# A change to a kernel

A Trainium2 kernel in Tile for eight cores. Each change is traced through the code before it is run; then its result is given, and at the end why.

## The inputs

From the reference program:

~~~python
D_MODEL = 1024
BATCH = 1
SEQ = 128
DEPTH = 2
DEC_BATCH = 1
DEC_SEQ = 512
PAST_LEN = 128
GRID_W = 64
HEAD_DIM = 64
N_HEADS = 8
N_KV_HEADS = 2
GROUP = N_HEADS // N_KV_HEADS
ATTN_W = N_HEADS * HEAD_DIM
KV_W = N_KV_HEADS * HEAD_DIM
WINDOW = 128
BLOCK = 128
HY_W = 512
FILT_EMB = 33
FILT_BANDS = (FILT_EMB - 1) // 2
FILT_HIDDEN = 64
D_FF = 2816
CONV_W = 3
ROPE_BASE = 10000.0
LN_EPS = 1e-5
DEEPNORM_ALPHA = (2 * DEPTH) ** 0.25
DEEPNORM_BETA = (8 * DEPTH) ** -0.25
IN_COLS = ATTN_W + 2 * KV_W + 3 * HY_W + 2 * D_MODEL
SPLITS = [ATTN_W, ATTN_W + KV_W, ATTN_W + 2 * KV_W, ATTN_W + 2 * KV_W + 3 * HY_W,
          ATTN_W + 2 * KV_W + 3 * HY_W + D_MODEL]
kernel_name = 'hybrid_dit_swa_hyena_deepnorm_step'
~~~

The reference program's inputs, by name, type and shape, before any split over the cores:

~~~text
x_prompt: bfloat16 [1, 128, 1024]
x_sample: bfloat16 [1, 512, 1024]
cache_k: bfloat16 [1, 2, 128, 2, 64]
cache_v: bfloat16 [1, 2, 128, 2, 64]
c: bfloat16 [1, 1024]
c_ctx: bfloat16 [1024]
w_ada: bfloat16 [2, 1024, 6144]
b_ada: bfloat16 [2, 6144]
w_in: bfloat16 [2, 1024, 4352]
attn_sink: bfloat16 [2, 8]
hy_conv_w: bfloat16 [2, 3, 1536]
hy_conv_b: bfloat16 [2, 1536]
filt_w1: bfloat16 [2, 33, 64]
filt_b1: bfloat16 [2, 64]
filt_freq1: bfloat16 [2, 64]
filt_w2: bfloat16 [2, 64, 64]
filt_b2: bfloat16 [2, 64]
filt_freq2: bfloat16 [2, 64]
filt_w3: bfloat16 [2, 64, 1024]
hy_bias: bfloat16 [2, 512]
w_pa: bfloat16 [2, 512, 1024]
w_pb: bfloat16 [2, 512, 1024]
w_out: bfloat16 [2, 1024, 1024]
ln1_g: bfloat16 [2, 1024]
ln1_b: bfloat16 [2, 1024]
w_up: bfloat16 [2, 1024, 5632]
ffn_conv_w: bfloat16 [2, 3, 2816]
ffn_conv_b: bfloat16 [2, 2816]
w_down: bfloat16 [2, 2816, 1024]
ln2_g: bfloat16 [2, 1024]
ln2_b: bfloat16 [2, 1024]
~~~

## The kernel

This version passes the check below. Parts that the changes do not touch are left out, as marked.

~~~python
import math
import numpy as np
import concourse.bass as bass
from concourse import mybir
BF = mybir.dt.bfloat16
F32 = mybir.dt.float32
I32 = mybir.dt.int32
AF = mybir.ActivationFunctionType
OP = mybir.AluOpType
AX = mybir.AxisListType
import ml_dtypes
BF_NP = ml_dtypes.bfloat16
# ... lines 13 to 37 left out
def _tables():
# ... lines 39 to 70 left out
    C, S = dft(512)
# ... lines 72 to 101 left out
def segs(c0, c1):
    out = []
    if c0 < 128:
        out.append((c0, min(c1, 128), 1))
    if c1 > 128:
        out.append((max(c0, 128), c1, 0))
# ... lines 108 to 110 left out
def lntiles(c0, c1):
    t = list(range(c0, c1 - 127, 128))
    if t[-1] + 128 < c1:
        t.append(c1 - 128)
    return t
def kernel(tc, ins, outs):
# ... lines 117 to 120 left out
    mm_ = nc.tensor.matmul
    V = nc.vector
    S = nc.scalar
# ... lines 124 to 126 left out
    with es:
        P1 = es.enter_context(tc.sbuf_pool(name="p1", bufs=1))
        P2 = es.enter_context(tc.sbuf_pool(name="p2", bufs=2))
        PW = es.enter_context(tc.sbuf_pool(name="pw", bufs=1))
        PA = es.enter_context(tc.sbuf_pool(name="pa", bufs=2))
        PS = es.enter_context(tc.psum_pool(name="ps", bufs=1))
        def psum(tag, dt=F32, w=512):
            return PS.tile([128, w], dt, name="ps_" + tag, tag="ps", bufs=8)
# ... lines 135 to 140 left out
        def loads_after(inst):
            gate_on[0] = inst
# ... lines 143 to 151 left out
        def load_ada(l, s):
            t = PA.tile([128, 8, 128], BF, name="ada", tag="ada")
            dma(t[:], ins["w_ada"][l].rearrange("(k p) n -> p k n", p=128)[:, :, bass.ds(pid * 128 + s * 1024, 128)])
            ada_t[l, s] = t
        load_ada(0, 1)
        load_ada(0, 0)
# ... lines 158 to 199 left out
        for l in range(2):
# ... lines 201 to 203 left out
            fw.append((w1b, w2b, w3))
        def load_filt(l):
            w1b, w2b, w3 = fw[l]
            dma(w1b[:], ins["filt_w1"][l])
            for h in (0, 64):
                dma(w2b[h:h + 64], ins["filt_w2"][l])
                dma(w3[h:h + 64], ins["filt_w3"][l].rearrange("k (d c) -> k d c", d=2)[:, :, bass.ds(pid * 64, 64)])
# ... lines 211 to 229 left out
        tp = psum("sm", BF, 1024)
# ... lines 231 to 235 left out
        V.tensor_tensor(out=cT[:, 2:4, :], in0=cF[:], in1=cT[:, 0:2, :], op=OP.subtract)
        vt = P1.tile([128, 72], F32, name="vt")
        vta = P1.tile([128, 12], F32, name="vta")
        tp = psum("sm", BF, 1024)
# ... lines 240 to 242 left out
        def vec_filt():
            tp = psum("sm", BF, 1024)
            nc.tensor.transpose(tp[:, 0:8], vbf[:], ident[0:8, 0:8])
            V.tensor_copy(vtf[:], tp[:, 0:8])
        def vec_a():
            tp = psum("sm", BF, 1024)
# ... lines 249 to 252 left out
        def vec_b():
            tp = psum("sm", BF, 1024)
# ... lines 255 to 260 left out
        def ada_chunk(l, s):
            ps = psum("sm")
            for k in range(8):
                mm_(ps[:, 0:4], ada_t[l, s][:, k, :], cT[:, :, k], start=k == 0, stop=k == 7)
            b = vta[:, 2 * s + l:2 * s + l + 1]
            add, mul = (1.0, None) if s in (1, 4) else (0.0, 0.5 if s == 2 else None)
            lo = P2.tile([128, 2], F32, name="alo", tag="alo")
            V.tensor_scalar(out=lo[:], in0=ps[:, 2:4], scalar1=b, scalar2=add, op0=OP.add, op1=OP.add)
            V.tensor_tensor(out=modv[l][:, s, :], in0=ps[:, 0:2], in1=lo[:], op=OP.add)
# ... lines 270 to 272 left out
        def affine(l, which_ln, lm, ssc, ssh):
# ... lines 274 to 276 left out
            V.scalar_tensor_tensor(out=t[:, 1, :], in0=modv[lm][:, ssc, :], scalar=vcol(b, l), in1=modv[lm][:, ssh, :],
                                   op0=OP.mult, op1=OP.add)
# ... lines 279 to 284 left out
            gather(eab[l, which_ln][:], o[:])
        crt = {}
        def corr(l, which_ln, W, nc_):
            h = nc_ // 2
            cp = P1.tile([4, nc_], BF, name=f"crp{l}{which_ln}", tag="crp")
            cs = P1.tile([4, nc_], BF, name=f"crs{l}{which_ln}", tag="crs")
            E = eab[l, which_ln]
            for q in range(2):
                ps = psum("at")
                for k in range(8):
                    mm_(ps[0:40, :h], E[:, k, :], W[:, k, q * h:(q + 1) * h], start=k == 0, stop=k == 7)
                S.copy(cp[:, q * h:(q + 1) * h], ps[0:4, :h])
                V.tensor_copy(cs[:, q * h:(q + 1) * h], ps[32:36, :h])
            crt[l, which_ln] = (cs, cp)
        def corr_mm(ps, p, key, o, c0, c1):
            sg = segs(c0, c1)
            for i, (s0, s1, w) in enumerate(sg):
                mm_(ps[0:p, s0 - c0:s1 - c0], crt[key][w][:, o:o + p], lnr["rw"][c0][:, s0 - c0:s1 - c0], start=False, stop=True, skip_group_check=True)
# ... lines 303 to 305 left out
        ax = P2.tile([128, 640], F32, name="ax", tag="ax")
        xp = psum("mm", BF, 1024)
# ... lines 308 to 311 left out
        h_sb = P2.tile([128, 640], BF, name="h", tag="h")
        for c0, c1, w in segs(0, 640):
            V.tensor_scalar(out=h_sb[:, c0:c1], in0=xp[:, c0:c1], scalar1=modv[0][:, 1, w:w + 1],
                            scalar2=modv[0][:, 0, w:w + 1], op0=OP.mult, op1=OP.add)
        hmod = S.mul(ax[:], xp[:, 0:640], ALPHA)
        load_filt(0)
# ... lines 318 to 320 left out
        e2 = P1.tile([128, 8, 640], BF, name="e2")
# ... lines 322 to 324 left out
        est = [[P1.tile([128, 8, 10], F32, name=f"est{a}{b}") for b in range(2)] for a in range(2)]
# ... lines 326 to 328 left out
        def gather(dst, src, pattern="R p f -> S p R f", mode="repeat"):
            cc, sems = cc_box
            s = sems.pop(0)
            inc = cc.remote_dma_broadcast_einops(dst, src, remote_sem=s, **{mode: pattern})
            cc.wait_inc(s, inc, acquire=[dst])
# ... lines 334 to 343 left out
        def filt_prep(l):
            w1b, w2b, w3 = fw[l]
            w1f = P1.tile([33, 64], F32, name=f"w1f{l}", tag="w1f")
            V.tensor_copy(w1f[:], w1b[:])
            w2f = P1.tile([128, 64], F32, name=f"w2f{l}", tag="w2f")
            V.tensor_copy(w2f[:], w2b[:])
            fq = P1.tile([128, 4], F32, name=f"fq{l}", tag="fq")
            for a in range(2):
                V.tensor_scalar(out=fq[:, 2 * a:2 * a + 1], in0=vtf[:, 2 + 4 * a + l:3 + 4 * a + l], scalar1=1.0 / (2 * math.pi),
                                scalar2=None, op0=OP.mult)
                V.tensor_tensor(out=fq[:, 2 * a + 1:2 * a + 2], in0=fq[:, 2 * a:2 * a + 1], in1=vtf[:, 4 * a + l:4 * a + l + 1],
                                op=OP.mult)
            fst[l] = (w1f, w2f, fq)
        def filt_mlp(l, a):
            w1f, w2f, fq = fst[l][0:3]
            M = 1.5 * 2.0 ** 23
            ps = psum("mm")
            for h in range(2):
                if a == 0:
                    mm_(ps[h * 64:(h + 1) * 64, 0:384], w1f[:], cst["feats"][:, h * 384:(h + 1) * 384], start=True, stop=True)
                else:
                    mm_(ps[h * 64:(h + 1) * 64, 0:384], w2f[h * 64:(h + 1) * 64, :], fst[l][3][h * 64:(h + 1) * 64, :], start=True, stop=True)
            u = P2.tile([128, 512], F32, name="fu", tag="t1", bufs=3)
            V.tensor_scalar(out=u[:, :384], in0=ps[:, :384], scalar1=fq[:, 2 * a:2 * a + 1],
                            scalar2=fq[:, 2 * a + 1:2 * a + 2], op0=OP.mult, op1=OP.add)
            rn = P2.tile([128, 512], F32, name="frn", tag="t2", bufs=1)
            V.tensor_scalar(out=rn[:, :384], in0=u[:, :384], scalar1=M, scalar2=None, op0=OP.add)
            V.scalar_tensor_tensor(out=u[:, :384], in0=rn[:, :384], scalar=-M, in1=u[:, :384], op0=OP.add, op1=OP.subtract)
            h = P1.tile([128, 384], F32 if a == 0 else BF, name=f"fh{a}", tag="u2" if a == 0 else "fh1")
            S.activation(h[:], u[:, :384], AF.Sin, scale=-2 * math.pi)
            fst[l] = fst[l] + (h,)
        def filt_w3(l):
            h2 = fst[l][4]
            hw = P1.tile([128, 5, 128], F32, name="fhw", tag="pt")
            psA = psum("mm")
            psB = psum("mm")
            w3v = fw[l][2][:].rearrange("k d c -> k (d c)")
            for q in range(5):
                h, c = divmod(q * 128, 384)
                o = psB[:, c:c + 128] if h else psA[:, c:c + 128]
                mm_(o, h2[h * 64:(h + 1) * 64, c:c + 128], w3v[h * 64:(h + 1) * 64], start=True, stop=True)
            wv = cst["win"]
            V.tensor_tensor(out=hw[:, 0:3, :], in0=psA[:, 0:384].rearrange("p (a b) -> p a b", a=3), in1=wv[:, 0:3, :], op=OP.mult)
            V.tensor_tensor(out=hw[:, 3:5, :], in0=psB[:, 0:256].rearrange("p (a b) -> p a b", a=2), in1=wv[:, 3:5, :], op=OP.mult)
            for i in (0, 1):
                V.tensor_tensor(out=hw[0:1, i, 0:64], in0=hw[0:1, i, 0:64], in1=hyb[:, l, :], op=OP.add)
            hsd = P1.tile([128, 2, 5, 64], BF, name="fhsd", tag="fhsd")
            V.tensor_tensor(out=hsd[:, 0], in0=hw[:, :, 0:64], in1=hw[:, :, 64:128], op=OP.add)
            V.tensor_tensor(out=hsd[:, 1], in0=hw[:, :, 64:128], in1=hw[:, :, 0:64], op=OP.subtract)
            fst[l] = hsd
        def filt_dft(l):
            hsd = fst[l]
            ps = psum("mm")
            D = cst["dft"]
            for cs in range(2):
                for j in range(4):
                    o = cs * 256 + j * 64
                    for i in range(4):
                        mm_(ps[:, o:o + 64], D[:, cs, i, j * 128:(j + 1) * 128], hsd[:, cs, 1 + i, :], start=i == 0, stop=i == 3)
# ... lines 403 to 406 left out
            ps = psum("mm")
            Dp = cst["dftp"]
            for cs in range(2):
                mm_(ps[:, cs * 64:cs * 64 + 64], Dp[:, cs, :], hsd[:, cs, 0, :], start=True, stop=True)
# ... lines 411 to 420 left out
        def ctx_fin(l, t):
            ck, cv = t
            ps = psum("sm", BF, 1024)
            nc.tensor.transpose(ps[0:64, 0:128], ck[:], ident[:])
            ckT = P1.tile([64, 128], BF, name=f"ckT{l}")
            V.tensor_copy(ckT[:], ps[0:64, 0:128])
            return ckT, cv
        def load_pab(l):
            t = PW.tile([128, 8, 128], BF, name="wpab", tag="wpab")
            dma(t[0:64], ins["w_pa"][l].rearrange("(k p) n -> p k n", p=64))
            dma(t[64:128], ins["w_pb"][l].rearrange("(k p) n -> p k n", p=64))
            t2 = PW.tile([128, 8, 128], BF, name="wout", tag="wout")
            dma(t2[:], ins["w_out"][l].rearrange("(k p) n -> p k n", p=128))
            return t, t2
        def load_up(l):
            t = PW.tile([128, 8, 704], BF, name="wup", tag="wup")
# ... lines 437 to 446 stand in the diff
            return sq
        def ln_stats(yf, parts, eslot):
            ps = psum("at")
            tl = [(t, sq, c0) for sq, c0, c1 in parts for t in lntiles(c0, c1)]
            m = len(tl)
            for i, (t, sq, c0) in enumerate(tl):
                mm_(ps[:, i:i + 1], yf[:, t:t + 128], onesdf[:], start=True, stop=True)
            for i, (t, sq, c0) in enumerate(tl):
                mm_(ps[:, m + i:m + i + 1], sq[:, t - c0:t - c0 + 128], onesd[:], start=True, stop=True)
            st = P2.tile([128, 10], F32, name="st", tag="st")
            S.copy(st[:, 0:2 * m], ps[:, 0:2 * m])
            gather(eslot[:, :, 0:2 * m], st[:, 0:2 * m])
# ... lines 459 to 465 stand in the diff
            sc = P2.tile([128, 5, 4], BF, name="lsc", tag="lsc")
            V.scalar_tensor_tensor(out=sqm, in0=mu, scalar=-1.0, in1=mu, op0=OP.mult, op1=OP.mult)
            V.tensor_copy(sc[:, 0:m, 0], mu)
            V.tensor_tensor(out=ve, in0=sqm, in1=sm[:, m:2 * m], op=OP.add)
            V.tensor_scalar(out=ve, in0=ve, scalar1=0.0, scalar2=EPS, op0=OP.max, op1=OP.add)
            wi = P2.tile([128, 5], I32, name="lwi", tag="lwi")
            V.tensor_scalar(out=wi[:, 0:m], in0=ve.bitcast(I32), scalar1=1, scalar2=None, op0=OP.logical_shift_right)
            V.tensor_scalar(out=y0.bitcast(I32), in0=wi[:, 0:m], scalar1=-1.0, scalar2=float(0x5F3759DF), op0=OP.mult, op1=OP.add)
            V.tensor_tensor(out=q, in0=y0, in1=y0, op=OP.mult)
            V.tensor_scalar(out=ys, in0=y0, scalar1=0.375, scalar2=None, op0=OP.mult)
            V.tensor_tensor(out=w1, in0=q, in1=ve, op=OP.mult)
            V.scalar_tensor_tensor(out=q, in0=w1, scalar=-10.0 / 3.0, in1=w1, op0=OP.add, op1=OP.mult)
            V.scalar_tensor_tensor(out=r, in0=q, scalar=5.0, in1=ys, op0=OP.add, op1=OP.mult)
            V.tensor_copy(sc[:, 0:m, 2], r)
            V.tensor_tensor(out=sc[:, 0:m, 1], in0=ve, in1=r, op=OP.mult)
            V.tensor_tensor(out=sc[:, 0:m, 3], in0=r, in1=sc[:, 0:m, 2], op=OP.subtract)
            return sc
        def ln_rows(sc, ranges):
# ... lines 484 to 486 left out
            pt = psum("at", BF, 1024)
            for i, t in enumerate(tl):
                nc.tensor.transpose(pt[0:4, i * 128:(i + 1) * 128], sc[:, i, :], ident[:])
            rw = P2.tile([4, 640], BF, name="rw", tag="rw")
# ... lines 491 to 496 left out
        def ln_rows2(t):
            rw, c0, ranges = t
            for r0, r1 in ranges:
                pr = psum("at")
                mm_(pr[:, :r1 - r0], cst["sel"][:, 0, :], rw[:, r0 - c0:r1 - c0], start=True, stop=True)
                S.copy(rbc[:, r0:r1], pr[:, :r1 - r0])
                lnr["rw"][r0] = rw[:, r0 - c0:r1 - c0]
        def ln_apply(yf, c0, c1, eng=None):
            n = c1 - c0
            pm = psum("at")
            mm_(pm[:, :n], cst["sel"][:, 1, :], lnr["rw"][c0], start=True, stop=True)
            t1 = P2.tile([128, 512], F32, name="t1", tag="t1", bufs=3)
# ... lines 509 to 517 left out
        layer_w = {}
        marks = {}
        ipp = {}
        def ip_mm(l, ci, j, B):
            c0, c1 = DCH[ci]
            n = c1 - c0
            src = e1[l]
            W = win_t[l]
            ps = psum("mm")
            for k in range(8):
                i = mm_(ps[:, :n], W[:, k, j * 128:(j + 1) * 128], src[:, k, c0:c1], start=k == 0, stop=k == 7)
                marks.setdefault(("in", l), i)
                if j == 3:
                    marks.setdefault(("gate", l), i)
            ipp[ci, j] = ps
        def ip_ev(l, ci, j, B):
            c0, c1 = DCH[ci]
            n = c1 - c0
            ps = ipp[ci, j]
# ... lines 537 to 545 left out
            if j == 0:
                ev(B["kq"][:, c0:c1], 0, 128, c0, c1, 0)
                for s0, s1, w in segs(c0, c1):
# ... lines 549 to 553 left out
                    if l:
                        cr = P2.tile([128, 260], F32, name="cr", tag="cr", bufs=1)
                        nc.gpsimd.tensor_tensor(out=cr[:, :ns], in0=cos, in1=rbc[:, s0:s1], op=OP.mult)
                        cos = cr[:, :ns]
                    pr = psum("at")
                    mm_(pr[:, :ns], cst["rot"][:], B["kq"][:, s0:s1], start=True, stop=True)
                    ta = P2.tile([128, 512], F32, name="ra", tag="t1", bufs=3)
                    V.tensor_tensor(out=ta[:, :ns], in0=ps[:, s0 - c0:s1 - c0], in1=cos, op=OP.mult)
                    tb = P2.tile([128, 512], F32, name="rb", tag="t2", bufs=1)
                    V.tensor_tensor(out=tb[:, :ns], in0=pr[:, :ns], in1=cst["sin"][:, s0 - 128:s1 - 128], op=OP.mult)
                    V.tensor_tensor(out=B["k"][:, s0:s1], in0=ta[0:64, :ns], in1=tb[0:64, :ns], op=OP.add)
                    nc.gpsimd.tensor_tensor(out=B["q"][:, s0:s1], in0=ta[64:128, :ns], in1=tb[64:128, :ns], op=OP.add)
# ... lines 566 to 572 left out
            else:
                src = ps[:, :n]
                if l:
                    t = P2.tile([128, 512], F32, name="gt", tag="t1", bufs=3)
# ... lines 577 to 580 left out
        def ip(l, ci, j, B):
            ip_mm(l, ci, j, B)
            ip_ev(l, ci, j, B)
        cwt = [None, None]
        def conv_diags(l):
            t = P1.tile([128, 6, 128], BF, name="cw", tag="cw")
            for r in range(3):
                nc.gpsimd.tensor_scalar(out=t[:, r, :], in0=ident[:], scalar1=vcol(r, l), scalar2=None, op0=OP.mult)
                nc.gpsimd.tensor_scalar(out=t[0:64, 3 + r, 0:64], in0=ident[0:64, 0:64], scalar1=vcol(4 + r, l, 0, 64), scalar2=None, op0=OP.mult)
            cwt[l] = t
        def conv(l, B, c0, c1):
            n = c1 - c0
            t = cwt[l]
            p1 = psum("mm")
            p2 = psum("mm")
            for s0, s1, w in segs(c0, c1):
                a = zc(s0)
                m = s1 - s0
                for r in range(3):
                    mm_(p1[:, s0 - c0:s1 - c0], t[:, r, :], zb1[:, a + r - 1:a + r - 1 + m], start=r == 0, stop=r == 2)
                for r in range(3):
                    mm_(p2[0:64, s0 - c0:s1 - c0], t[0:64, 3 + r, 0:64], zb2[:, a + r - 1:a + r - 1 + m], start=r == 0, stop=r == 2)
            S.activation(B["xx"][:, c0:c1], p1[:, :n], AF.Identity, bias=vcol(3, l))
            V.scalar_tensor_tensor(out=B["uv"][0:64, c0:c1], in0=p2[0:64, :n], scalar=vcol(7, l, 0, 64), in1=B["xx"][0:64, c0:c1],
                                   op0=OP.add, op1=OP.mult)
        def uv_trans(l, B, b0, b1):
            tp = psum("at", BF, 1024)
# ... lines 608 to 612 left out
        def hy_dft(l, B, sample):
            nf = 4 if sample else 1
            wd = nf * 64
            ps = psum("at")
            for cs in range(2):
                for j in range(nf):
                    o = cs * wd + j * 64
                    for i in range(nf):
                        lhs = cst["dft"][:, cs, i, j * 128:(j + 1) * 128] if sample else cst["dftp"][:, cs, :]
                        mm_(ps[:, o:o + 64], lhs, B["uvT"][:, (1 if sample else 0) + i, 0:64], start=i == 0, stop=i == nf - 1)
            hst[sample] = ps
        def hy_prod(l, B, sample):
# ... lines 625 to 628 left out
            p1 = P2.tile([128, 512], F32, name="hp1", tag="t1", bufs=3)
            p2 = P2.tile([128, 512], F32, name="hp2", tag="t2", bufs=1)
# ... lines 631 to 633 left out
            V.tensor_tensor(out=yf[:, 0, :wd], in0=p1[:, :wd], in1=p1[:, wd:2 * wd], op=OP.add)
            V.tensor_tensor(out=yf[:, 1, :wd], in0=p2[:, wd:2 * wd], in1=p2[:, :wd], op=OP.subtract)
            hst[sample] = yf
        def hy_idft_mm(l, B, sample):
            nf = 4 if sample else 1
            n = 512 if sample else 128
            yf = hst[sample]
            py = psum("mm")
            for cs in range(2):
                for j in range(nf):
                    rhs = cst["idft"][:, cs, j, :] if sample else cst["dftp"][:, 2 + cs, :]
                    mm_(py[64:128, :n], yf[:, cs, j * 64:(j + 1) * 64], rhs, start=(cs == 0 and j == 0), stop=(cs == 1 and j == nf - 1))
            hst[sample] = py
        def hy_out(l, B, sample):
            n = 512 if sample else 128
            c0 = 128 if sample else 0
            py = hst[sample]
            V.tensor_tensor(out=B["ah"][64:128, c0:c0 + n], in0=B["xx"][64:128, c0:c0 + n], in1=py[64:128, :n], op=OP.mult)
        def att_scores(l, B, bs):
            ckT, cv = layer_w[l]["ctx"]
            st = []
            for b in bs:
                ps = psum("mm")
                if b < 0:
                    nk = 1
                    mm_(ps[:, 0:128], B["q"][:, 0:128], B["kq"][0:64, 0:128], start=True, stop=True)
                    vs = [B["uvT"][:, 0, 64:128]]
                else:
                    q = B["q"][:, 128 + b * 128:256 + b * 128]
                    lo, hi = max(b - 1, 0), min(b + 2, 4)
                    nk = 1 + hi - lo
                    first = True
                    if b > 0:
                        mm_(ps[:, 128:256], ident[:], cst["mask"][:, 0:128], start=True, stop=False, skip_group_check=True)
                        first = False
                    if b < 3:
                        mm_(ps[:, (nk - 1) * 128:nk * 128], ident[:], cst["mask"][:, 128:256], start=first, stop=False, skip_group_check=True)
                    mm_(ps[:, 0:128], q, ckT[:], start=False, stop=False, skip_group_check=True)
                    mm_(ps[:, 128:nk * 128], q, B["k"][:, 128 + lo * 128:128 + hi * 128], start=False, stop=True, skip_group_check=True)
# ... lines 673 to 679 stand in the diff
            for i, (b, ps, w, vs, _) in enumerate(st):
# ... lines 681 to 689 stand in the diff
            return sm
        def att_norm(st, sm):
            nb = len(st)
            V.tensor_tensor(out=sm[:, 4, 0:nb], in0=sm[:, 2, 0:nb], in1=sm[:, 3, 0:nb], op=OP.add)
            V.reciprocal(sm[:, 5, 0:nb], sm[:, 4, 0:nb])
            D = P2.tile([128, 2, 128], BF, name="ad", tag="ad")
# ... lines 696 to 703 stand in the diff
                for t in range(w // 128):
                    mm_(pt[:, t * 128:(t + 1) * 128], e[:, t * 128:(t + 1) * 128], D[:, i, :], start=True, stop=True)
                p = P2.tile([128, 512], BF, name="apt", tag="apt")
                if i == 0:
                    S.copy(p[:, :w], pt[:, :w])
# ... lines 709 to 718 stand in the diff
            tp = psum("sm", BF, 1024)
            nc.tensor.transpose(tp[:, 0:64], B["kq"][0:64, 0:128], ident[0:64, 0:64])
            kvt = P2.tile([128, 128], BF, name="kvt", tag="kvt")
            V.tensor_copy(kvt[:, 0:64], tp[:, 0:64])
            V.tensor_copy(kvt[:, 64:128], B["uvT"][:, 0, 64:128])
            B["kvt"] = kvt
        def kv_out(l, B):
            gather(ekv[:], B["kvt"][:])
            for r in (0, 4):
                nc.sync.dma_start(out=outs[2][0, l, :, r // 4, :], in_=ekv[:, r, 0:64])
                nc.sync.dma_start(out=outs[3][0, l, :, r // 4, :], in_=ekv[:, r, 64:128])
        def proj(l, B, ci):
            c0, c1 = UCH[ci]
            n = c1 - c0
            wpab, wout = layer_w[l]["pab"]
# ... lines 734 to 740 stand in the diff
            V.scalar_tensor_tensor(out=ta[:, :n], in0=B["g"][:, 0, c0:c1], scalar=1.0, in1=pa[:, :n], op0=OP.add, op1=OP.mult)
            V.scalar_tensor_tensor(out=tb[:, :n], in0=B["g"][:, 1, c0:c1], scalar=1.0, in1=pb[:, :n], op0=OP.add, op1=OP.mult)
            V.tensor_tensor(out=B["mg"][:, c0:c1], in0=ta[:, :n], in1=tb[:, :n], op=OP.add)
            gather(e3[:, :, c0:c1], B["mg"][:, c0:c1])
        def out_mm(l, B, ci):
            c0, c1 = UCH[ci]
            n = c1 - c0
            wpab, wout = layer_w[l]["pab"]
            po = psum("mm")
            for r in range(8):
                mm_(po[:, :n], wout[:, r, :], e3[:, r, c0:c1], start=r == 0, stop=r == 7)
            for s0, s1, w in segs(c0, c1):
                V.scalar_tensor_tensor(out=B["ax"][:, s0:s1], in0=po[:, s0 - c0:s1 - c0], scalar=modv[l][:, 2, w:w + 1],
                                       in1=B["ax"][:, s0:s1], op0=OP.mult, op1=OP.add)
            scale_a(B["ax"], c0, c1, ab[l, 1], B["h2"])
            gather(e4[:, :, c0:c1], B["h2"][:, c0:c1])
            return ln_sq(B["ax"], c0, c1), c0, c1
        def out_fin(l, B, ci):
            c0, c1 = UCH[ci]
            n = c1 - c0
            t1 = ln_apply(B["ax"], c0, c1, nc.gpsimd)
            S.activation(B["ax2"][:, c0:c1], t1[:, :n], AF.Identity, scale=agb[:, 0 + l:1 + l], bias=agb[:, 2 + l:3 + l])
        upp = {}
# ... lines 764 to 770 stand in the diff
                for k in range(8):
                    x = mm_(ps[0:p, :n], wup[:, k, w * 352 + i * 128:w * 352 + i * 128 + p], e4[:, k, c0:c1], start=k == 0, stop=k == 7)
                    marks.setdefault(("up", l), x)
                upp[ci, i, w] = ps
        cvs = {}
        def up_e1(l, B, ci, i):
            c0, c1 = UCH[ci]
            d0, d1 = DCH[ci]
            n = c1 - c0
            p = 128 if i < 2 else 96
            ps, pv = upp[ci, i, 0], upp[ci, i, 1]
# ... lines 782 to 786 left out
            val = B["val"][i]
            S.copy(val[0:p, c0:c1], pv[0:p, :n])
            cvt = P2.tile([128, 512], F32, name="cvt", tag="t1", bufs=3)
# ... lines 790 to 794 left out
            cvs[ci, i] = cvt
            nc.gpsimd.tensor_tensor(out=val[0:p, c0:c1], in0=val[0:p, c0:c1], in1=rbc[0:p, c0:c1], op=OP.mult)
        def up_e2(l, B, ci, i):
            d0, d1 = DCH[ci]
            p = 128 if i < 2 else 96
            cvt = cvs[ci, i]
            for s0, s1, w in segs(d0, d1):
# ... lines 802 to 804 left out
                V.scalar_tensor_tensor(out=o, in0=zg[i][0:p, a - 1:a - 1 + m], scalar=vcol(8 + 3 * i, l, 0, p), in1=o, op0=OP.mult, op1=OP.add)
                V.scalar_tensor_tensor(out=o, in0=zg[i][0:p, a + 1:a + 1 + m], scalar=vcol(10 + 3 * i, l, 0, p), in1=o, op0=OP.mult, op1=OP.add)
            ge = P2.tile([128, 384], BF, name="ge", tag="ge")
            S.activation(ge[0:p, :d1 - d0], cvt[0:p, :d1 - d0], AF.Gelu)
            cvs[ci, i] = ge
        def up_e3(l, B, ci, i):
            d0, d1 = DCH[ci]
            p = 128 if i < 2 else 96
            V.tensor_tensor(out=B["u2"][0:p, i, d0:d1], in0=cvs[ci, i][0:p, :d1 - d0], in1=B["val"][i][0:p, d0:d1], op=OP.mult)
# ... lines 814 to 820 stand in the diff
                    p = 128 if i < 2 else 96
                    mm_(ps[:, :n], wdn[0:p, i, d * 128:(d + 1) * 128], B["u2"][0:p, i, c0:c1], start=i == 0, stop=i == 2)
                if d % 2:
                    V.tensor_copy(B["pt"][:, d, c0:c1], ps[:, :n])
                else:
                    S.copy(B["pt"][:, d, c0:c1], ps[:, :n])
            if ds[-1] == 7:
                gather(e5[:, :, c0:c1], B["pt"][:, :, c0:c1], "R p S f -> S p R f", "rearrange")
        def post_mm(l, B, ci):
            c0, c1 = DCH[ci]
            n = c1 - c0
            ps = psum("mm")
            for r in range(8):
                mm_(ps[:, :n], ident[:], e5[:, r, c0:c1], start=r == 0, stop=r == 7)
            for s0, s1, w in segs(c0, c1):
                V.scalar_tensor_tensor(out=B["ax2"][:, s0:s1], in0=ps[:, s0 - c0:s1 - c0], scalar=modv[l][:, 5, w:w + 1],
                                       in1=B["ax2"][:, s0:s1], op0=OP.mult, op1=OP.add)
            if l == 0:
                scale_a(B["ax2"], c0, c1, ab[l, 2], B["hn"])
                gather(e1[1][:, :, c0:c1], B["hn"][:, c0:c1])
            postq[ci] = ln_sq(B["ax2"], c0, c1), c0, c1
        postq = {}
        def post_st(l, B, ci):
            ln_stats(B["ax2"], [postq[ci]], est[1][ci])
        def post_fin(l, B, ci, last):
            c0, c1 = DCH[ci]
# ... lines 847 to 850 left out
            else:
                o = B["fo"]
                V.tensor_scalar(out=o[:, c0:c1], in0=t1[:, :n], scalar1=vcol(22, l), scalar2=vcol(23, l), op0=OP.mult, op1=OP.add)
                i0 = (c0 + 127) // 128 if ci == 0 else DCH[0][1] // 128
                i1 = c1 // 128
                m = i1 - i0
                tp = psum("mm", BF, 1024)
                for i in range(m):
                    nc.tensor.transpose(tp[:, i * 128:(i + 1) * 128], o[:, (i0 + i) * 128:(i0 + i + 1) * 128], ident[:])
                ot = P2.tile([128, 4, 128], BF, name="ot", tag="ot", bufs=1)
                V.tensor_copy(ot[:, 0:m, :], tp[:, :m * 128].rearrange("p (a b) -> p a b", b=128))
                eo = e1[0][:].rearrange("p a b -> p (a b)").rearrange("p (i r d) -> p i r d", r=8, d=128)
                gather(eo[:, i0:i0 + m], ot[:, 0:m, :], "R p i d -> S p i R d")
# ... lines 864 to 866 left out
        def bufs_for(l, ax_t):
# ... lines 868 to 875 left out
            B["ah"] = P1.tile([128, 640], BF, name="ah", tag="ah")
            B["mg"] = P1.tile([128, 640], BF, name="mg", tag="kq")
            B["fo"] = P1.tile([128, 640], BF, name="fo", tag="kq")
            B["h2"] = P2.tile([128, 640], BF, name="h2", tag="h")
            B["hn"] = P2.tile([128, 640], BF, name="hn", tag="h")
            B["u2"] = P1.tile([128, 3, 640], BF, name="u2", tag="u2")
            B["val"] = [P1.tile([128, 640], BF, name=f"val{i}", tag=f"val{i}") for i in range(3)]
            B["pt"] = P1.tile([128, 8, 640], BF, name="pt", tag="pt")
            B["ax"] = ax_t
            B["ax2"] = P2.tile([128, 640], F32, name="ax2", tag="ax")
            if l == 0:
                B["axn"] = P2.tile([128, 640], F32, name="axn", tag="ax")
            return B
        def warm(n):
            ps = psum("at")
# ... lines 891 to 945 stand in the diff
            up_e1(l, B, 0, 0)
            up_mm(l, B, 0, 2)
            up_e1(l, B, 0, 1)
            up_e2(l, B, 0, 0)
            up_e1(l, B, 0, 2)
            up_mm(l, B, 1, 0)
            up_e2(l, B, 0, 1)
# ... lines 953 to 960 left out
            down(l, B, 0)
            out_fin(l, B, 0)
            up_mm(l, B, 1, 2)
            up_e2(l, B, 1, 1)
            up_e1(l, B, 1, 2)
            up_e3(l, B, 1, 0)
            out_fin(l, B, 1)
# ... lines 968 to 975 stand in the diff
            down(l, B, 1, range(4, 8))
        ET = mybir.EngineType
        order = es.enter_context(tc.manual_schedule(engines={ET.PE, ET.DVE, ET.Activation, ET.Pool, ET.SP}))
        with tc.collective(replica_groups=ALL, sems=24,
                           shared_outs=[t[:] for t in (e1[0], e1[1], e2, e3, e4, e5, ekv)] + [t[:] for a in est for t in a] + [t[:] for t in eab.values()]) as cc:
            cc_box[0] = cc
            cc_box[1] = list(cc.sems)
            for c0, c1 in DCH:
                gather(e1[0][:, :, c0:c1], h_sb[:, c0:c1])
            loads_after(hmod)
# ... lines 986 to 990 left out
            load_const("dft", [128, 2, 4, 512], tabs["dft"][:, :, :, :])
            ctx0 = load_ctx(0)
            load_const("dftp", [128, 4, 128], tabs["dftp"][:, :, :])
            load_const("mask", [128, 256], tabs["mask"][:, :])
            load_ada(0, 3)
            load_ada(0, 4)
            load_const("idft", [128, 2, 4, 512], tabs["idft"][:, :, :, :])
# ... lines 998 to 1010 stand in the diff
            ip(0, 1, 2, B0)
            ip(0, 1, 1, B0)
            conv(0, B0, 0, 382)
            conv(0, B0, 382, 640)
            filt_w3(0)
# ... lines 1016 to 1022 stand in the diff
            filt_dft(0)
            def f0c():
                vec_b()
# ... lines 1026 to 1060 stand in the diff
            corr(0, 2, win_t[1], 640)
            post_mm(0, B0, 1)
            rw = ln_rows(sc, DCH[0:1])
            ip_mm(1, 0, 2, B1)
            post_st(0, B0, 1)
            ln_rows2(rw)
            ip_ev(1, 0, 2, B1)
            ip(1, 0, 1, B1)
            ip_mm(1, 0, 0, B1)
# ... lines 1070 to 1085 stand in the diff
        with tc.collective(replica_groups=ALL, sems=24,
                           shared_outs=[t[:] for t in (e1[0], e2, e3, e4, e5, ekv)] + [t[:] for a in est for t in a]) as cc:
            cc_box[0] = cc
            cc_box[1] = list(cc.sems)
            def g1a():
                post_fin(0, B0, 0, False)
                post_fin(0, B0, 1, False)
            ip_mm(1, 1, 2, B1)
            ip_mm(1, 1, 1, B1)
            rw = ln_rows(scB, DCH[1:2])
            ip_mm(1, 1, 0, B1)
            ln_rows2(rw)
            ip_ev(1, 1, 2, B1)
            ip_ev(1, 1, 1, B1)
            uv_trans(1, B1, 0, 2)
            sp1 = att_scores(1, B1, [-1])
            conv(1, B1, 382, 640)
            ip_ev(1, 1, 0, B1)
# ... lines 1104 to 1110 stand in the diff
            ln_rows2(rw)
            post_st(1, B1, 1)
            post_fin(1, B1, 0, True)
            sc = ln_chain(3, est[1][1])
            rw = ln_rows(sc, DCH[1:2])
            ln_rows2(rw)
            post_fin(1, B1, 1, True)
~~~

## The check

Each version is built for the chip and then run in the instruction-level simulator with its race detector on. The run must end, and the outputs must be finite and agree with the reference within bounds. A version can fail by a data race, a semaphore race, a deadlock, NaN or inf, wrong values, a read of memory that it has not written, or a refusal by the build. The simulator fills memory that was never written with NaN and refuses most reads of bytes that still belong to an earlier tile. Tile gives a tile its slot at its first write; tiles of one tag take their slots in the order in which the code first writes them, while other ready work may be reordered; a deadlock over slots is found when the kernel is built.

## Change 1, to the kernel above

~~~diff
--- before.py
+++ after.py
@@ -437,10 +437,12 @@
             src = ins["w_up"][l].rearrange("(k p) n -> p k n", p=128)
             dma(t[:, :, 0:352], src[:, :, bass.ds(pid * 352, 352)])
             dma(t[:, :, 352:704], src[:, :, bass.ds(pid * 352 + 2816, 352)])
+            return t
+        def load_dn(l):
             t2 = PW.tile([128, 3, 1024], BF, name="wdn", tag="wdn")
             dma(t2[:, 0:2, :], ins["w_down"][l][0:256].rearrange("(k p) n -> p k n", p=128))
             dma(t2[0:96, 2, :], ins["w_down"][l][256:352])
-            return t, t2
+            return t2
         def ln_sq(yf, c0, c1):
             sq = P2.tile([128, 384], BF, name="sq", tag="sq")
             S.activation(sq[:, :c1 - c0], yf[:, c0:c1], AF.Square)
@@ -459,7 +461,7 @@
         lnr = {"rw": {}}
         def ln_chain(m, eslot):
             sm = P2.tile([128, 10], F32, name="lsm", tag="lsm")
-            V.tensor_reduce(out=sm[:, 0:2 * m], in_=eslot[:, :, 0:2 * m].rearrange("p r f -> p f r"), axis=AX.X, op=OP.add)
+            marks["chain"] = V.tensor_reduce(out=sm[:, 0:2 * m], in_=eslot[:, :, 0:2 * m].rearrange("p r f -> p f r"), axis=AX.X, op=OP.add)
             mu = sm[:, 0:m]
             w = P2.tile([128, 7, 5], F32, name="lw", tag="lw")
             sqm, ve, w1, y0, r, q, ys = (w[:, a, 0:m] for a in range(7))
@@ -673,7 +675,6 @@
                     vs = [cv[:]] + [B["uvT"][:, 1 + t, 64:128] for t in range(lo, hi)]
                 st.append([b, ps, nk * 128, vs, None])
             return st
-        aec = [0]
         def att_soft(l, st):
             nb = len(st)
             sm = P2.tile([128, 6, 4], F32, name="asm", tag="asm", bufs=4)
@@ -681,9 +682,11 @@
                 V.tensor_reduce(out=sm[:, 0, i:i + 1], in_=ps[:, :w], axis=AX.X, op=OP.max)
                 V.tensor_scalar(out=sm[:, 1, i:i + 1], in0=sm[:, 0, i:i + 1], scalar1=-0.125, scalar2=sinkf[:, l:l + 1], op0=OP.mult, op1=OP.min)
             for i, (b, ps, w, vs, _) in enumerate(st):
-                k = aec[0] % 4
-                e = P2.tile([128, 512], BF, name="ae", tag="h") if k == 3 else P1.tile([128, 512], BF, name="ae", tag=f"val{k}")
-                aec[0] += 1
+                k = b
+                if b < 0:
+                    e = P2.tile([128, 384], BF, name="ae", tag="ge")
+                else:
+                    e = P2.tile([128, 512], BF, name="ae", tag="h") if k == 3 else P1.tile([128, 512], BF, name="ae", tag=f"val{k}")
                 S.activation(e[:, :w], ps[:, :w], AF.Exp, scale=0.125, bias=sm[:, 1, i:i + 1], accum_out=sm[:, 2, i:i + 1])
                 st[i][4] = e
             S.activation(sm[:, 3, 0:nb], sm[:, 1, 0:nb], AF.Exp, bias=sinkp[:, l:l + 1])
@@ -696,8 +699,7 @@
             for i in range(nb):
                 V.tensor_scalar(out=D[:, i, :], in0=ident[:], scalar1=sm[:, 5, i:i + 1], scalar2=None, op0=OP.mult)
             return D
-        def att_pv(l, B, st, D):
-            po = psum("at")
+        def att_pt(st, D):
             pts = []
             for i, (b, ps, w, vs, e) in enumerate(st):
                 pt = psum("at")
@@ -709,10 +711,13 @@
                 else:
                     V.tensor_copy(p[:, :w], pt[:, :w])
                 pts.append(p)
+            return pts
+        def att_po(l, B, st, pts):
+            po = psum("at")
             for i, (b, ps, w, vs, e) in enumerate(st):
                 nk = w // 128
                 for t in range(nk):
-                    mm_(po[0:64, i * 128:(i + 1) * 128], vs[t], pts[i][:, t * 128:(t + 1) * 128], start=t == 0, stop=t == nk - 1)
+                    x = mm_(po[0:64, i * 128:(i + 1) * 128], vs[t], pts[i][:, t * 128:(t + 1) * 128], start=t == 0, stop=t == nk - 1)
             o = 128 + st[0][0] * 128
             V.tensor_copy(B["ah"][0:64, o:o + len(st) * 128], po[0:64, 0:len(st) * 128])
         def kv_prep(l, B):
@@ -734,7 +739,7 @@
             pa = psum("mm")
             pb = psum("mm")
             for r in range(8):
-                mm_(pa[:, :n], wpab[0:64, r, :], e2[0:64, r, c0:c1], start=r == 0, stop=r == 7)
+                marks["proj", l, ci] = mm_(pa[:, :n], wpab[0:64, r, :], e2[0:64, r, c0:c1], start=r == 0, stop=r == 7)
                 mm_(pb[:, :n], wpab[64:128, r, :], e2[64:128, r, c0:c1], start=r == 0, stop=r == 7)
             ta = P2.tile([128, 512], F32, name="ma", tag="t1", bufs=3)
             tb = P2.tile([128, 512], F32, name="mb", tag="t2", bufs=1)
@@ -764,7 +769,7 @@
         def up_mm(l, B, ci, i, which=(0, 1)):
             c0, c1 = UCH[ci]
             n = c1 - c0
-            wup, wdn = layer_w[l]["up"]
+            wup, wdn = layer_w[l]["up"], layer_w[l].get("dn")
             p = 128 if i < 2 else 96
             for w in which:
                 ps = psum("mm")
@@ -814,7 +819,7 @@
         def down(l, B, ci, ds=range(8)):
             c0, c1 = DCH[ci]
             n = c1 - c0
-            wup, wdn = layer_w[l]["up"]
+            wup, wdn = layer_w[l]["up"], layer_w[l].get("dn")
             for d in ds:
                 ps = psum("at")
                 for i in range(3):
@@ -891,55 +896,69 @@
             for i in range(n):
                 mm_(ps[:], ident[:], cst["dft"][:, 0, 0, :], start=True, stop=True)
         def front3(l, B, h, sp):
+            gi = iter([(0, 3), (0, 4)] if l == 0 else [])
+            gate = []
+            def g_mm():
+                for a in gi:
+                    ip_mm(l, a[0], a[1], B)
+                    gate.append(a)
+                    break
+            def g_ev():
+                while gate:
+                    a = gate.pop(0)
+                    ip_ev(l, a[0], a[1], B)
             hy_dft(l, B, False)
             hy_dft(l, B, True)
             mp = att_soft(l, sp)
             s01 = att_scores(l, B, [0, 1])
             hy_prod(l, B, False)
+            dp = att_norm(sp, mp)
             hy_prod(l, B, True)
             s23 = att_scores(l, B, [2, 3])
+            pp = att_pt(sp, dp)
+            g_mm()
             m01 = att_soft(l, s01)
-            if l == 0:
-                ip_mm(l, 0, 3, B)
+            att_po(l, B, sp, pp)
+            hy_idft_mm(l, B, False)
+            hy_idft_mm(l, B, True)
             m23 = att_soft(l, s23)
+            g_ev()
+            d01 = att_norm(s01, m01)
+            p01 = att_pt(s01, d01)
+            hy_out(l, B, False)
+            hy_out(l, B, True)
+            g_mm()
+            att_po(l, B, s01, p01)
+            gather(e2[:, :, 0:384], B["ah"][:, 0:384])
+            d23 = att_norm(s23, m23)
+            p23 = att_pt(s23, d23)
+            ip_mm(l, 1, 3, B)
+            att_po(l, B, s23, p23)
+            gather(e2[:, :, 384:640], B["ah"][:, 384:640])
+            g_ev()
+            ip_ev(l, 1, 3, B)
             if "c" in h:
                 h["c"]()
-            hy_idft_mm(l, B, False)
-            hy_idft_mm(l, B, True)
-            dp = att_norm(sp, mp)
-            att_pv(l, B, sp, dp)
-            if l == 0:
-                ip_ev(l, 0, 3, B)
-                ip_mm(l, 0, 4, B)
-            d01 = att_norm(s01, m01)
-            hy_out(l, B, False)
-            hy_out(l, B, True)
-            att_pv(l, B, s01, d01)
-            gather(e2[:, :, 0:384], B["ah"][:, 0:384])
-            if l == 0:
-                ip_ev(l, 0, 4, B)
-            ip_mm(l, 1, 3, B)
-            d23 = att_norm(s23, m23)
-            att_pv(l, B, s23, d23)
-            gather(e2[:, :, 384:640], B["ah"][:, 384:640])
-            ip_ev(l, 1, 3, B)
             ip(l, 1, 4, B)
         def back(l, B, h):
             run = lambda k: h[k]() if k in h else None
             proj(l, B, 0)
             proj(l, B, 1)
+            run("p")
             kv_prep(l, B)
+            corr(l, 1, layer_w[l]["up"], 704)
             run("e")
-            corr(l, 1, layer_w[l]["up"][0], 704)
+            q0 = out_mm(l, B, 0)
             run("a")
-            q0 = out_mm(l, B, 0)
             q1 = out_mm(l, B, 1)
             ln_stats(B["ax"], [q0, q1], est[0][0])
             run("b")
+            warm(5 if l else 3)
             sc = ln_chain(5, est[0][0])
             up_mm(l, B, 0, 0)
             run("c")
             up_mm(l, B, 0, 1, (0,))
+            run("k")
             rw = ln_rows(sc, UCH)
             up_mm(l, B, 0, 1, (1,))
             ln_rows2(rw)
@@ -968,8 +987,8 @@
             up_e3(l, B, 1, 1)
             up_e2(l, B, 1, 2)
             kv_out(l, B)
+            post_mm(l, B, 0)
             run("d")
-            post_mm(l, B, 0)
             up_e3(l, B, 1, 2)
             down(l, B, 1, range(4))
             post_st(l, B, 0)
@@ -998,13 +1017,14 @@
             load_win_b(0, win_t[0])
             load_const("sel", [4, 2, 128], tabs["sel"][:, :, :])
             pab0 = load_pab(0)
+            up0 = load_up(0)
             vec_filt()
             vec_a()
             filt_prep(0)
             filt_mlp(0, 0)
             B0 = bufs_for(0, ax)
+            conv_diags(0)
             vectors_b()
-            conv_diags(0)
             ip(0, 0, 2, B0)
             ip(0, 0, 1, B0)
             filt_mlp(0, 1)
@@ -1016,7 +1036,7 @@
             ip_mm(0, 0, 0, B0)
             ip_mm(0, 1, 0, B0)
             uv_trans(0, B0, 0, 5)
-            layer_w[0] = {"ctx": ctx_fin(0, ctx0), "pab": pab0}
+            layer_w[0] = {"ctx": ctx_fin(0, ctx0), "pab": pab0, "up": up0}
             ip_ev(0, 0, 0, B0)
             ip_ev(0, 1, 0, B0)
             sp0 = att_scores(0, B0, [-1])
@@ -1026,35 +1046,37 @@
                 ada_chunk(0, 3)
                 ada_chunk(0, 4)
                 affine(0, 1, 0, 4, 3)
+            def f0p():
+                loads_after(marks["proj", 0, 0])
                 load_ada(0, 2)
+                load_filt(1)
                 load_ada(0, 5)
-                loads_after(marks["gate", 0])
-                layer_w[0]["up"] = load_up(0)
-                load_filt(1)
             def f0e():
+                filt_prep(1)
+                filt_mlp(1, 0)
                 ada_chunk(0, 2)
                 ada_chunk(0, 5)
-                load_ada(1, 1)
-                load_ada(1, 0)
-                filt_prep(1)
-                filt_mlp(1, 0)
             front3(0, B0, {"c": f0c}, sp0)
             def f0k():
                 loads_after(marks["up", 0])
+                load_ada(1, 1)
+                load_ada(1, 0)
+                layer_w[0]["dn"] = load_dn(0)
                 win_t[1] = load_win_a(1)
                 load_win_r(1, win_t[1])
                 load_win_b(1, win_t[1])
                 box.append(load_ctx(1))
                 load_ada(1, 3)
                 load_ada(1, 4)
-            def f0l():
+            def f0a():
                 ada_chunk(1, 1)
                 ada_chunk(1, 0)
                 affine(0, 2, 1, 1, 0)
+            def f0l():
                 filt_dft(1)
                 conv_diags(1)
             box = []
-            back(0, B0, {"e": f0e, "a": lambda: filt_mlp(1, 1), "b": lambda: filt_w3(1), "c": f0k, "d": f0l})
+            back(0, B0, {"p": f0p, "e": f0e, "k": f0a, "a": lambda: filt_mlp(1, 1), "b": lambda: filt_w3(1), "c": f0k, "d": f0l})
             ctx1 = box[0]
             B1 = bufs_for(1, B0["axn"])
             sc = ln_chain(3, est[1][0])
@@ -1070,16 +1092,17 @@
             conv(1, B1, 0, 382)
             ip_ev(1, 0, 0, B1)
             layer_w[1] = {"ctx": ctx_fin(1, ctx1)}
-            loads_after(marks["in", 1])
+            scB = ln_chain(3, est[1][1])
+            loads_after(marks["chain"])
             layer_w[1]["pab"] = load_pab(1)
             layer_w[1]["up"] = load_up(1)
+            layer_w[1]["dn"] = load_dn(1)
             ada_chunk(1, 3)
             ada_chunk(1, 4)
             affine(1, 1, 1, 4, 3)
             load_ada(1, 2)
             load_ada(1, 5)
             ip(1, 0, 3, B1)
-            scB = ln_chain(3, est[1][1])
             def f1e():
                 ada_chunk(1, 2)
                 ada_chunk(1, 5)
@@ -1104,7 +1127,7 @@
             ip(1, 0, 4, B1)
             uv_trans(1, B1, 2, 5)
             front3(1, B1, {}, sp1)
-            back(1, B1, {"e": f1e, "a": g1a})
+            back(1, B1, {"e": f1e, "p": g1a})
             sc = ln_chain(3, est[1][0])
             post_mm(1, B1, 1)
             rw = ln_rows(sc, DCH[0:1])
~~~

### Trace

1. Hunks in order.
- `load_up` splits into `load_up` (tag wup) and `load_dn` (tag wdn).
- `marks["chain"]` holds the reduce of `ln_chain`.
- `att_soft` picks tags by block: ge for b=-1, val0..2 and h for 0..3.
- `att_pv` becomes `att_pt` (apt, one ps bank per block) and `att_po` (one bank).
- `proj` records a mark; `up_mm` and `down` use the keys "up" and "dn".
- `front3` is reordered.
- `back` gains hooks p and k, an earlier `corr`, `out_mm` 0 before hook a, a `warm`, and `post_mm` before d.
- The main body loads wup early, swaps `conv_diags(0)` with `vectors_b()`, and moves loads and ada chunks.
- `scB` is computed earlier, and `g1a` goes from a to p.

2. Is a weight missing when read? `layer_w[0]` now holds `"up": up0`, from `load_up(0)` before `vec_filt()`. `corr(l, 1, layer_w[l]["up"], 704)` gets the tile itself, matching the new return. "dn" is set in `f0k` (hook c), and `down(l, B, 0)` comes after. Earlier `up_mm` calls use `.get("dn")`, so None is bound and never indexed. In layer 1 both loads stand before `back(1, ...)`. Each tag has one slot, and the layer 0 readers (`up_mm`, `corr`, `down`) all precede the layer 1 loads. Closed.

3. Do the exp tiles collide? For b=-1, `w` is 128, which fits the 384-wide "ge" tile. Blocks 0, 1, 2 take val0, val1, val2, and 3 takes tag h. Each e is last read in `att_pt`. Tag h (two slots) in order: `h_sb`, ae, h2, hn, ae, h2; each second predecessor has its last read in code before the new write. `B["val"]` is first written in `up_e1`, after `att_pt`. "ge" is next written in `up_e2`. No new tag exists, and no shape exceeds the old maximum.

4. Does tag apt (two slots) overflow? `pp` is one tile, read by `att_po(l, B, sp, pp)` before `p01` is written. `p01` has two tiles, read before `p23` has two. Tag ad: dp, d01, d23 are each consumed by the `att_pt` directly after. asm has four slots for three tiles. It fits.

5. PSUM: every tile shares tag "ps" with 8 slots. Trip through `front3(0)`:
- sp holds 1; the two `hy_dft` make 3; `att_soft(sp)` leaves 2.
- s01 makes 4; two `hy_prod` leave 2; s23 makes 4.
- `att_pt(sp)` peaks at 5, back to 4; `g_mm` makes 5.
- m01 leaves 3; `att_po` peaks at 4; two `hy_idft_mm` make 5.
- m23 leaves 3; `g_ev` leaves 2; `att_pt` peaks at 4 at most; `hy_out` leaves 0.
- `g_mm` makes 1, and `ip_mm(l, 1, 3, B)` 2, with at most two `att_pt` banks or one `att_po` bank beside them.

The limit of 8 is not met. In layer 1 `gi` is empty, so `g_mm` and `g_ev` do nothing; `ip(1, 0, 3, B1)` and `ip(1, 0, 4, B1)` stand in the main body.

6. Do the gathers of e2 see complete rows? Columns 0:384 need `ah[0:64]` from sp (o = 0) and s01 (o = 128, 256 wide), and `ah[64:128]` from both `hy_out`. All four precede `gather(e2[:, :, 0:384], ...)`. Columns 384:640 need s23 with o = 384. Complete.

7. Can the ada slots (two) deadlock? Order of first writes: (0,1), (0,0), (0,3), (0,4), (0,2), (0,5), (1,1), (1,0), (1,3), (1,4), (1,2), (1,5). (0,2) needs `ada_chunk(0, 3)`, which is in `f0c`, inside `front3` and before hook p. (1,1) needs `ada_chunk(0, 2)` in `f0e`, before c. (1,3) is written in `f0k` (c) while its slot is freed only by `ada_chunk(1, 1)` in `f0a` (k), later in code. Does that chunk hang on something queued behind the load? It needs ada (1,1), first in `f0k`, cT, vta and a bank; between c and k stands only `up_mm(l, B, 0, 1, (0,))`, which reads wup and e4, loaded and gathered earlier. `load_dn(0)` is ahead of the waiting load too. The wait ends.

8. `post_mm` now precedes hook d, and `scale_a(B["ax2"], c0, c1, ab[l, 2], ...)` needs `affine(0, 2, 1, 1, 0)`. That moved from `f0l` to `f0a` at hook k, long before. Its inputs `modv[1]` slices 1 and 0 come from the two chunks right above it. At k the live banks are three from `up_mm`, plus one per chunk.

9. Hook e: `filt_prep(1)` reads what `load_filt(1)` brings in `f0p`, gated by `marks["proj", 0, 0]`, set in `proj(l, B, 0)`. The fh0 tile (tag u2) is written in e, read in a, and `B["u2"]` is first written in `up_e3`. fhw (tag pt) is written and read in b, before `down`. The filter order prep, 0, 1, w3, dft holds over e, e, a, b, d.

10. `corr(l, 1, ...)` before e reads `eab[l,1]`, filled by `affine` in `f0c` for layer 0 and in the main body for layer 1. crs and crp have one slot; for layer 1 the preceding pair belongs to (0,2), whose layer 1 input projections all precede. `g1a` at p: `post_fin` must write `B1["ax"]` before `out_mm` adds to it, and p precedes both `out_mm`. Its rows `lnr["rw"]` were set by `ln_rows2(rw)` earlier, and `back(1)` replaces them only after.

11. mg has tag "kq"; the tag of `B["kq"]`, which `kv_prep` reads after `proj`, is on a line left out. If shared, mg would wait for the transpose in `kv_prep`, with hook p now between. TensorE would need at most four `proj` banks, two from `g1a` and one more: 7 of 8, so it still runs through.

12. `warm`: identity against a 512-wide dft block into one bank, which the Trainium skill's PSUM page gives as the per-matmul limit of 512 fp32. The tile is never read, and dft stays resident, since these matmuls themselves read it.

13. `scB` moved up: est[1][1] was gathered in `post_st(0, B0, 1)`, earlier. lsc has two slots; sc of chunk 0 was already consumed by `ln_rows(sc, DCH[0:1])`. The gate `marks["chain"]` is that reduce and depends on no load after it.

14. `conv_diags(0)` before `vectors_b()`: it reads `vcol` 0..2 and 4..6. The bodies of `vec_a`, `vec_b` and `vectors_b` are left out. `vec_a()` stands above both; that it fills these columns cannot be checked in print. Nothing printed shows a fault.

15. Forecast: no fault follows from the printed lines. The riskiest access is the load of ada (1,3) into a slot still held, closed by `f0a` at k needing only loads queued before it. The unseen source of the conv columns is the remaining doubt.

Verdict before the run: it passes the check (chance of passing: 82 in 100).

### Result

The version passed the check.

## Why change 1 passed

A near version read memory that it had not written, or went out of bounds:

~~~text
concourse.bass_interp.WorkerFailure: Worker process crashed during simulation: 1 (exit code 1)
Worker 1 raised RuntimeError: Attempt to read data for sbuf tensor axn_351 (id: 100) accessed memory that's potentially conflicting with
- ax_169 (line 306, id: 35)
~~~

From that version to this one:

~~~diff
--- before.py
+++ after.py
@@ -1128,5 +1128,5 @@
             uv_trans(1, B1, 2, 5)
             front3(1, B1, {}, sp1)
-            back(1, B1, {"e": f1e, "a": g1a})
+            back(1, B1, {"e": f1e, "p": g1a})
             sc = ln_chain(3, est[1][0])
             post_mm(1, B1, 1)
~~~

The place most easily broken is the residual that layer 1 inherits. `B1 = bufs_for(1, B0["axn"])` makes `B1["ax"]` the tile axn. The only visible caller that can fill it is `g1a`, with `post_fin(0, B0, 0, False)` and `post_fin(0, B0, 1, False)`; the writing lines inside `post_fin` are left out. `out_mm` both reads and writes it: `out=B["ax"][:, s0:s1]` with `in1=B["ax"][:, s0:s1]`.

The old `back` ran `run("a")` before `q0 = out_mm(l, B, 0)`. This change puts that `out_mm` first, so hook a is now too late. The line `back(1, B1, {"e": f1e, "p": g1a})` keeps it right, because `run("p")` stands after the two `proj` calls and ahead of both `out_mm`.

The near version differs only in leaving `g1a` at "a". There axn is read before its fill. Tag "ax" has two slots for ax, ax2 and axn, in that order of first write, so axn takes the place of ax. The message says this: a read of axn_351 conflicts with ax_169. The reading instruction is likely the `scalar_tensor_tensor` in `out_mm`; the message does not name it.

The deciding rule, from the check's description: the simulator refuses most reads of bytes that still belong to an earlier tile.

On a chip. No chip run of this version is shown, and a pass in the simulator leaves that open.

The trace in hindsight. The forecast was right, and step 10 decided it: `post_fin` must write `B1["ax"]` before `out_mm` adds to it, and "p precedes both `out_mm`". Step 15 ranked the ada slot as the riskiest access, while the near version broke at the place step 10 closed. Steps 10, 11 and 14 rest on left-out lines: the body of `post_fin`, the tag of `B["kq"]`, and the bodies of `vec_a`, `vec_b` and `vectors_b`. The pass settles steps 11 and 14 for the checker: no deadlock over the kq tag and no unwritten conv column. It also settles the ada wait of step 7.

To carry over. When a change moves a call past a hook, list what each layer hangs on that hook, and check that any hook that first fills a tile still runs before the moved call reads it.
